# A change to a kernel

A Trainium2 kernel in raw Bass. Each change is traced through the code before it is run; then its result is given, and at the end why.

## The inputs

From the reference program:

~~~python
D_MODEL = 1024
BATCH = 1
SEQ = 256
DEPTH = 2
GRID_W = 64
CTX_LEN = 256
N_EVEN = (DEPTH + 1) // 2
N_ODD = DEPTH // 2
HEAD_DIM = 64
ATTN_HEADS = 8
KV_HEADS = 2
GQA_GROUP = ATTN_HEADS // KV_HEADS
WINDOW = 128
ATTN_BLOCK = 128
ROPE_BASE = 10000.0
GMLP_GROUPS = 8
GMLP_DIM = 64
CHUNK = 128
Q_W = ATTN_HEADS * HEAD_DIM
KV_W = KV_HEADS * HEAD_DIM
A_W = GMLP_GROUPS * GMLP_DIM
IN_W = Q_W + 2 * KV_W + 2 * A_W
MIX_W = Q_W + A_W
POOL_WINDOWS = (2, 4, 8, 16)
POOL_GROUPS = 4
POOL_DIM = D_MODEL // POOL_GROUPS
PEER_HEADS = 8
PEER_NKEYS = 128
PEER_EXPERTS = PEER_NKEYS * PEER_NKEYS
PEER_TOPK = 16
PEER_DKEY = 256
PEER_DHALF = PEER_DKEY // 2
PEER_BLOCK = 128
N_MOD = 6
EPS = 1e-6
N_HEADS = D_MODEL // HEAD_DIM
SB_HEADS = N_HEADS // 4
DIL_HEADS = N_HEADS - SB_HEADS
DIL_PATTERNS = ((128, 1), (512, 4), (2048, 16))
DIL_GROUP_HEADS = DIL_HEADS // len(DIL_PATTERNS)
OUT_WIDTH = (SB_HEADS + DIL_GROUP_HEADS) * HEAD_DIM
BLOCK = 128
N_BUCKETS = 32
D_FF = 2816
def setup_inputs(seed=0):
    out = dict(first_inputs(seed))
    for name, value in second_inputs(seed + 1).items():
        if name != "x":
            out[name + "_2"] = value
    return out
def setup_inputs(seed=0):
    import zlib
    import numpy as np
    out = dict(_drawn_inputs(seed))
    spreads = {}
    factors = {'norm1_g': 3.052,
     'attn_sink': 64.0,
     'gmlp_b_s': 4.895,
     'pool_scale': 5.198,
     'attn_q_norm_2': 8.0,
     'attn_k_norm_2': 8.0,
     'rw_w1_2': 8.0,
     'rw_w2_2': 8.0,
     'rw_a0_2': 2.88,
     'rw_a1_2': 3.211,
     'rw_a2_2': 3.201,
     'rw_kk_2': 28.752,
     'rw_lnx_b_2': 23.297,
     'rw_lnx_g_2': 2.943}
    for name, (base, spread) in spreads.items():
        noise = np.random.default_rng([zlib.crc32(name.encode()), seed]).standard_normal(out[name].shape)
        drawn = base * np.exp(spread * noise) if base else spread * noise
        out[name] = __import__('jax').numpy.asarray(drawn.astype(out[name].dtype))
    for name, factor in factors.items():
        out[name] = (out[name] * factor).astype(out[name].dtype)
    return out
~~~

## The kernel

This version passes the check below. Parts that the changes do not touch are left out, as marked.

~~~python
import contextlib
import numpy as np
import concourse.bass as bass
from concourse import mybir
F32 = mybir.dt.float32
U32 = mybir.dt.uint32
F32R = mybir.dt.float32r
ALU = mybir.AluOpType
ACT = mybir.ActivationFunctionType
AX = mybir.AxisListType.X
P = 128
SEQ = 256
# ... lines 13 to 18 left out
HD = 64
# ... lines 20 to 30 left out
BLK = 256
# ... lines 32 to 36 left out
TRIANGLE = 3 * P
RH = 16
C = 32
CH = P // C
# ... lines 41 to 50 left out
CONST_PARTS = [("ident", P), ("pick", 8), ("after", P), ("lt", P), ("le", P), ("ends", CH), ("iota16", 16),
               ("strict", 3 * P), ("window", NT * 512), ("cos", NT * HD), ("sin", NT * HD)]
def layout_constants():
    t = np.arange(SEQ)
    pi = np.arange(P)
    same = (pi[:, None] // C) == (pi[None, :] // C)
    quarter = HD // 4
    inv = np.power(np.float32(10000.0), -np.arange(quarter, dtype=np.float32) / np.float32(quarter))
    row, col = (t // 64).astype(np.float32), (t % 64).astype(np.float32)
    ar, ac = row[:, None] * inv[None, :], col[:, None] * inv[None, :]
    cos = np.concatenate([np.cos(ar), np.cos(ar), np.cos(ac), np.cos(ac)], 1)
    sin = np.concatenate([-np.sin(ar), np.sin(ar), -np.sin(ac), np.sin(ac)], 1)
    window = np.zeros((SEQ, 512), np.float32)
    window[:, :SEQ] = np.where(np.abs(t[:, None] - t[None, :]) <= 128, 0.0, NEG)
    s = pi % C
    lt, le = s[:, None] < s[None, :C], s[:, None] <= s[None, :C]
    odd = (pi // C % 2 == 1)[:, None]
    chunk_mask = np.where(odd, np.concatenate([le, lt], 1), np.concatenate([lt, le], 1))
    def tiles(a):
        return a.reshape(NT, P, -1).transpose(1, 0, 2).reshape(P, -1)
    parts = {
        "ident": np.eye(P), "pick": pi[:, None] == 16 * np.arange(8)[None, :], "after": (pi[:, None] > pi[None, :]),
        "lt": same & (pi[:, None] < pi[None, :]), "le": same & (pi[:, None] <= pi[None, :]),
        "ends": (pi[:, None] // C) == np.arange(CH)[None, :],
        "iota16": np.broadcast_to(np.arange(16), (P, 16)),
        "strict": np.concatenate([pi[:, None] < t[None, :], pi[:, None] < pi[None, :]], 1),
        "window": tiles(window), "cos": tiles(cos), "sin": tiles(sin),
    }
    consts = np.concatenate([np.asarray(parts[n], np.float32) for n, _ in CONST_PARTS], 1)
    bands = np.zeros((len(POOL_WINDOWS), SEQ, SEQ), np.float32)
    for g, w in enumerate(POOL_WINDOWS):
        lo, hi = np.clip(t - w // 2, 0, SEQ), np.clip(t + w // 2, 0, SEQ)
        inside = (t[:, None] >= lo[None, :]) & (t[:, None] < hi[None, :])
        bands[g] = inside / (hi - lo).astype(np.float32)[None, :] - np.eye(SEQ)
    dist = np.arange(512) - (SEQ - 1)
    half = N_BUCKETS // 2
    large = half + (np.log(np.maximum(dist, 1).astype(np.float32) / half) / np.log(MAX_DISTANCE / half)
                    * (N_BUCKETS - half)).astype(np.int32)
    bucket = np.where(dist < half, dist, np.minimum(large, N_BUCKETS - 1))
    onehot = np.zeros((N_BUCKETS + 1, DIL_GROUPS, 512), np.float32)
    for g, (w, r) in enumerate(DIL_PATTERNS):
        ok = (dist >= 0) & (dist % r == 0) & (dist <= w)
        for j in range(512):
            if ok[j]:
                onehot[bucket[j], g, j] = 1.0 / SCALE
            else:
                onehot[N_BUCKETS, g, j] = 1.0
    chunks = np.concatenate([same & (pi[:, None] > pi[None, :]), chunk_mask, lt, le], 1).astype(np.float32)
    bands = bands.reshape(len(POOL_WINDOWS), NT, P, SEQ).transpose(2, 0, 1, 3).reshape(P, -1)
    return {"consts": np.ascontiguousarray(consts), "chunks": chunks, "bands": np.ascontiguousarray(bands), "onehot": onehot,
            "edge_mask": (pi[None, :] == P - 8 + pi[:, None] // TOPK).astype(np.float32)}
class Count:
    def __init__(self, nc, name):
        self.sem, self.n = nc.alloc_semaphore(name), 0
    def up(self, ins, by=1):
        ins.then_inc(self.sem, by)
        self.n += by
        return self.n
class Kit:
    def __init__(self, nc, dram):
        self.nc, self.dram, self.counts, self.taken = nc, dram, {}, 0
        self.bank = [nc.alloc_psum_tensor(f"bank{i}", [P, 512], F32) for i in range(8)]
        self.step = {e: Count(nc, f"{e}_step") for e in ("dve", "act", "pool")}
    def count(self, name):
        if name not in self.counts:
            self.counts[name] = Count(self.nc, name)
        return self.counts[name]
    def sb(self, name, shape, dt=F32):
        self.taken += 1
        return self.nc.sbuf_tensor(f"{name}_{self.taken}", shape, dt)
    def dve(self, ins):
        self.nc.vector.wait_ge(self.step["dve"].sem, self.step["dve"].up(ins))
    def pool(self, ins):
        self.nc.gpsimd.wait_ge(self.step["pool"].sem, self.step["pool"].up(ins))
    def act(self, ins):
        self.nc.scalar.wait_ge(self.step["act"].sem, self.step["act"].up(ins))
    def roots(self, act, jobs):
        ready, made = self.count("variance_ready"), self.count("root_made")
# ... lines 129 to 134 stand in the diff
    def __init__(self, kit):
        nc = kit.nc
        self.ring = nc.alloc_sbuf_tensor("weight_ring", [P, SLOTS, 2048], F32)
        self.landed = [nc.alloc_semaphore(f"block_landed{i}") for i in range(SLOTS)]
        self.multiplied = nc.alloc_semaphore("block_multiplied")
        self.blocks, self.issued, self.used = [], 0, 0
    def add(self, srcs):
        self.blocks += srcs
    def tile(self, b, kc):
        return self.ring[:, b % SLOTS, :].rearrange("p (k n) -> p k n", k=kc)
    def issue(self, sp, upto):
        for b in range(self.issued, min(upto, len(self.blocks))):
            if b >= SLOTS:
                sp.wait_ge(self.multiplied, b - SLOTS + 1)
            src = self.blocks[b]
            dst = self.tile(b, src.shape[1]) if src.shape[1] * src.shape[2] == 2048 else self.ring[:, b % SLOTS, 0:src.shape[2]].unsqueeze(1)
            sp.dma_start(dst, src).then_inc(self.landed[b % SLOTS], 16)
        self.issued = max(self.issued, min(upto, len(self.blocks)))
    def wait(self, pe, b):
        pe.wait_ge(self.landed[b % SLOTS], 16 * (b // SLOTS + 1))
def bcast(row, n):
    return row.partition_broadcast(P).rearrange("p a n -> p (a n)")
def columns(w):
    return [w[b].rearrange("p (k n) -> p k n", k=KD) for b in range(w.shape[0])]
class ModRows:
    MULTIPLIED = [(0, 2), (0, 4), (1, 1), (1, 0)]
    SUMMED = [(0, 3), (0, 5), (1, 2)]
    LATE = [(1, 3), (1, 4), (1, 5)]
    LINES = MULTIPLIED[0:2] + SUMMED[0:2] + MULTIPLIED[2:] + SUMMED[2:]
    def __init__(self, kit, dram):
        self.kit, self.dram = kit, dram
        self.vectors = self.LINES
        self.chunks = [(l, v, c) for l, v in self.MULTIPLIED for c in range(MOD_CHUNKS)]
        self.halves = len(self.SUMMED) * KD
        self.landed = [kit.count(f"mod_chunk_landed{i}") for i in range(MOD_SLOTS)]
        self.half_landed = [kit.count(n) for n in ("mod_half_landed0", "mod_half_landed1_sb_logw", "mod_half_landed2_sb_after")]
        self.late_landed = self.landed + self.half_landed + [kit.count(n) for n in (
            "columns_landed_late5", "consts_landed_late6", "x_landed_late7")]
        self.multiplied, self.added = kit.count("mod_chunk_multiplied"), kit.count("mod_line_added")
        self.accumulated, self.reduced, self.sum_added = (kit.count(n) for n in (
            "mod_half_accumulated_sb_log", "mod_sum_reduced_sb_kept", "mod_sum_added_quarter_summed"))
        self.biased, self.stored = kit.count("mod_bias_landed"), kit.count("mod_row_stored")
        self.at = {"multiply": 0, "add": 0, "fetch": 0, "accumulate": 0, "half": HALF_SLOTS}
        self.done = []
    def place(self, ring, half_ring, sums, lines, cwide):
        self.ring, self.half_ring, self.sums, self.lines, self.cwide = ring, half_ring, sums, lines, cwide
    def line(self, vector):
        return self.lines[self.LINES.index(vector)]
    def row(self, layer, v):
        return bcast(self.dram["mod_rows"][layer:layer + 1, v * D:(v + 1) * D], D)
    def stored_at(self, vector):
        assert vector in self.done
        return 16 * len(self.done)
    def partial(self, pe, bank, w, c):
        for kk in range(2):
            k = 2 * c + kk
            for j in range(4):
                mm = self.kit.nc.tensor.matmul(bank[32 * j:32 * j + 32, 0:BLK], self.cwide[:, k, :],
                                               w[:, kk, j * BLK:(j + 1) * BLK], start=(k == 0), stop=(k == KD - 1))
        return mm
    def multiply(self, pe, n):
        for b in range(self.at["multiply"], self.at["multiply"] + n):
            v, c = b // MOD_CHUNKS, b % MOD_CHUNKS
            pe.wait_ge(self.landed[b % MOD_SLOTS].sem, 16 * (b // MOD_SLOTS + 1))
            if c == 0 and v >= 1:
                pe.wait_ge(self.added.sem, v)
            self.partial(pe, self.kit.bank[6], self.ring[:, b % MOD_SLOTS, :].rearrange("p (k n) -> p k n", k=2), c) \
                .then_inc(self.multiplied.sem, 1)
        self.at["multiply"] += n
    def reduce(self, pe, i):
        pe.wait_ge(self.accumulated.sem, KD * (i + 1))
        if i:
            pe.wait_ge(self.sum_added.sem, i)
        for j in range(4):
            mm = self.kit.nc.tensor.matmul(self.kit.bank[7][32 * j:32 * j + 32, 0:BLK], self.kit.ones[:, 0:32],
                                           self.sums[:, i % 2, j * BLK:(j + 1) * BLK], start=True, stop=True)
        self.reduced.up(mm)
# ... lines 212 to 299 left out
def opening(kit, dram, rows, bias, xc, hcT, x_hi, x_lo, junk, sc, gains, first_halves):
# ... lines 301 to 313 left out
    with kit.sb("ss", [P, 3, 2 * NT]) as ss, kit.sb("first_rows", [P, 2, BLK]) as part, \
            kit.sb("columns", [P, 5 * KD]) as cols, kit.sb("c_silu", [P, 2, KD]) as cs, nc.Block() as block:
# ... lines 316 to 319 left out
        def _(sp):
            cols_in.up(sp.dma_start(cols[:], dram["columns"]), 16)
            W.issue(sp, 1)
            consts_in.up(sp.dma_start(kit.consts[:], dram["consts"]), 16)
# ... lines 324 to 370 left out
        def _(act):
            act.wait_ge(cols_in.sem, 16)
            siluced.up(nc.scalar.activation(cs[:].rearrange("p v k -> p (v k)"), cols[:, 0:2 * KD], ACT.Silu))
# ... lines 374 to 390 left out
        def _(dve):
# ... lines 392 to 420 left out
            for i in range(2):
                src = kit.bank[7][:, 0:32].rearrange("p (a i j v) -> p a i j v", a=2, i=2, j=4)[:, :, i]
                bias_col = cols[:, 2 * KD:4 * KD].rearrange("p (a j i) -> p a j i", a=2, i=2)[:, :, :, i]
# ... lines 424 to 426 left out
            ready.up(nc.vector.scalar_tensor_tensor(out=gains[:], in0=sc[:, 1], scalar=1.0,
                                                    in1=cols[:, 4 * KD:5 * KD].unsqueeze(2).to_broadcast([P, KD, 2]),
# ... lines 429 to 443 left out
def first_block(kit, dram, rows, vec, bias, shared):
# ... lines 445 to 451 left out
    with contextlib.ExitStack() as stack:
# ... lines 453 to 482 left out
        bank = lambda b: kit.bank[b % 2][:, :].rearrange("p (t n) -> p t n", t=2)
# ... lines 484 to 488 left out
        with nc.Block() as block:
# ... lines 490 to 746 left out
            def _(dve):
# ... lines 748 to 822 left out
                def low_cat(j):
                    T, k = TURNS[j]
                    dve.wait_ge(cat_high.sem, ch0 + j + 1)
                    there = slice(T * P, (T + 1) * P)
                    cat_low.up(nc.vector.tensor_tensor(x_lo[:, k:k + 4, there], kit.bank[TURN_BANKS[j]][:, :].rearrange("p (n t) -> p n t", n=4),
                                                       x_hi[:, k:k + 4, there].bitcast(F32), ALU.subtract))
                def add_gated(j):
                    dve.wait_ge(W.multiplied, b0 + nb + j + 1)
                    cols = slice(j * BLK, (j + 1) * BLK)
                    if j == 0:
                        dve.wait_ge(gate_in.sem, gi0 + 16)
                    ins = nc.vector.tensor_tensor(tmp[:], bank(j), g1[:, cols].unsqueeze(1).to_broadcast([P, NT, BLK]), ALU.mult)
                    projected.up(ins)
                    dve.wait_ge(projected.sem, pr0 + j + 1)
                    kit.dve(nc.vector.tensor_tensor(x[:, :, cols], x[:, :, cols], tmp[:], ALU.add))
# ... lines 838 to 916 left out
def experts(kit, dram, rows, vec, late_bias, shared):
# ... lines 918 to 973 left out
    with kit.sb("rows", [P, ROW_SLOTS, 2 * D]) as ring, kit.sb("keysT", [P, 2, P]) as keysT, \
# ... lines 975 to 1015 left out
        edge_picks = slice((PH - EARLY) * TOPK, PH * TOPK)
# ... lines 1017 to 1093 left out
        def _(pe):
# ... lines 1095 to 1124 left out
            def spread_row(n):
                _, stage, part = SPREAD[n // 2]
                here = slice(32 * (part + n % 2), 32 * (part + n % 2) + 32)
# ... lines 1128 to 1265 left out
        def _(act):
# ... lines 1267 to 1274 left out
            def take_query(q):
# ... lines 1276 to 1282 left out
                here = slice(tiles[0] * P, (tiles[-1] + 1) * P)
# ... lines 1284 to 1322 left out
            for j, (L, hh, T, k, kind) in enumerate(slots):
                n = hh * TOPK + k
                r, eye = slice(0, SHORT if kind == PART else P), kit.ident
                its_dot, its_gate, its_weight = (a[r, T, n:n + 1] for a in (dot, gate, weight))
                if kind == EDGE:
                    e, eye = slice(hh - (PH - EARLY), hh - (PH - EARLY) + 1), mask
# ... lines 1329 to 1450 left out
        def _(dve):
# ... lines 1452 to 1513 left out
            def finish(T, last, factor):
                dve.wait_ge(summed.sem, su0 + last + 1)
                for half, bank in enumerate(sums(last)):
                    cols = slice(half * 512, (half + 1) * 512)
                    made = nc.vector.tensor_tensor(out[:, cols], bank[:, :], factor[:, cols], ALU.mult)
# ... lines 1519 to 1527 left out
            def mix(T):
# ... lines 1529 to 1532 left out
                for i in range(2):
                    cols = slice(i * 512, (i + 1) * 512)
                    made = nc.vector.tensor_tensor(out[:, cols], kit.bank[2 + i][:, :], pool_scale[:, cols], ALU.mult)
# ... lines 1536 to 1552 left out
            for j, (L, hh, T, k, kind) in enumerate(slots):
                s, n = j % ROW_SLOTS, hh * TOPK + k
                r = slice(0, SHORT if kind == PART else P)
# ... lines 1556 to 1699 left out
        for j, (values, indices, data, spare, _) in enumerate(jobs):
# ... lines 1701 to 1730 left out
    def __init__(self, kit, halves, gain, banks, pieces, behind=True):
        self.kit, self.halves, self.gain, self.banks, self.pieces, self.behind = kit, halves, gain, banks, pieces, behind
# ... lines 1733 to 1768 left out
        self.kit.nc.scalar.activation(self.halves.root, self.halves.squares, ACT.Sqrt, scale=1.0 / D, bias=self.kit.eps) \
# ... lines 1770 to 1783 left out
        self.kit, self.halves, self.nb, self.b0 = kit, halves, nb, kit.weights.used
# ... lines 1785 to 1797 left out
        w, hi, _ = self.halves.block(self.kit, g)
# ... lines 1799 to 1803 left out
class FeedForward(SplitBlocks):
# ... lines 1805 to 1842 left out
    def up_products(self, pe, f, reg=None, late=None):
        nc, W, halves = self.kit.nc, self.kit.weights, self.halves
        for v in range(2):
# ... lines 1846 to 1853 left out
            for s, k in order:
# ... lines 1855 to 1859 left out
                cols = slice(s * P, (s + 1) * P)
                nc.tensor.matmul(bank[:, :], w_hi[:, k, cols], halves.pair[:, k, :], start=(k == 0), stop=False, skip_group_check=True)
                mm = nc.tensor.matmul(bank[:, SEQ:2 * SEQ], w_lo[:, k, cols], halves.hi[:, k, :], start=False, stop=(k == KD - 1),
# ... lines 1863 to 1880 left out
        kit, nc = self.kit, self.kit.nc
# ... lines 1882 to 1930 left out
        kit, nc, halves = self.kit, self.kit.nc, self.halves
# ... lines 1932 to 1998 left out
        return self.kit.nc.vector.scalar_tensor_tensor(out=xs, in0=self.kit.bank[4 + 2 * T + half][:, :],
                                                       scalar=self.halves.half[:, T:T + 1], in1=xs, op0=ALU.mult, op1=ALU.add)
def halves_of(kit, stack, shared=()):
# ... lines 2002 to 2050 left out
class Attention:
# ... lines 2052 to 2057 left out
        self.kit, self.halves, self.project = kit, halves, project
# ... lines 2059 to 2095 left out
    def side(self, j):
        return slice(j % 2 * HD, (j % 2 + 1) * HD)
# ... lines 2098 to 2104 left out
        kit = self.kit
# ... lines 2106 to 2146 left out
        bank = self.kit.bank[hh % 2]
        after, ones, ident = (self.steps[:, i] for i in range(3))
# ... lines 2149 to 2162 left out
        bank = self.kit.bank[self.SCORE_BANKS[n % 4]]
# ... lines 2164 to 2167 left out
    def mix(self, pe, n):
# ... lines 2169 to 2172 left out
        for kt in range(NT):
            v_high, v_low = (v[:, kt, g, j // 2 * P:(j // 2 + 1) * P] for v in (self.v_high, self.v_low))
            queries, cols = slice(kt * P, SEQ), slice(kt * SEQ, (kt + 2) * P if kt == 0 else TRIANGLE)
            for i, (v, p) in enumerate(((v_low, p_high), (v_high, p_low), (v_high, p_high))):
                mm = self.kit.nc.tensor.matmul(out[:, queries], v, p[:, cols], start=(g == 0 and kt == 0 and i == 0 and j < 2),
                                               stop=(g == DIL_GROUPS - 1 and kt == NT - 1 and i == 2), skip_group_check=True)
        mm.then_inc(self.mixed.sem, 1)
    def stick_mix(self, pe):
        for hh in range(SB_HEADS):
            pe.wait_ge(self.exped.sem, self.at["exped"] + 8 + hh + 1)
            out = self.kit.bank[1][self.side(hh), hh // 2 * SEQ:(hh // 2 + 1) * SEQ]
            for kt in range(NT):
                cols = slice(0, SEQ) if kt == 0 else slice(SEQ, TRIANGLE)
                mm = self.kit.nc.tensor.matmul(out[:, kt * P:SEQ], self.sb_v[:, kt, hh * HD:(hh + 1) * HD], self.lg[:, hh, cols],
# ... lines 2187 to 2233 left out
    def cat_parts(self, which):
        parts = [(self.kit.bank[1], slice(0, P), slice(0, 2))] if which else [(self.kit.bank[(4, 6)[j]], self.side(j), slice(2, 4)) for j in range(2)]
        return [(bank[a, :].rearrange("p (c n) -> p c n", c=2), self.c_high[a, cols], self.c_low[a, cols]) for bank, a, cols in parts]
    def make_cat_high(self, act, which):
        act.wait_ge(self.mixed.sem, self.at["mixed"] + 12 + which)
        for source, high, _ in self.cat_parts(which):
# ... lines 2240 to 2245 left out
        nc, kit = self.kit.nc, self.kit
# ... lines 2247 to 2252 left out
        nc, kit = self.kit.nc, self.kit
# ... lines 2254 to 2259 left out
        nc, kit = self.kit.nc, self.kit
# ... lines 2261 to 2279 left out
        nc, kit = self.kit.nc, self.kit
# ... lines 2281 to 2289 left out
        self.kit.nc.vector.scalar_tensor_tensor(out=lg, in0=z, scalar=0.0, in1=lg, op0=ALU.max, op1=ALU.add).then_inc(self.softened.sem, 1)
# ... lines 2291 to 2567 left out
def time_mix(kit, dram, out):
    sb = kit.sb
    with sb("R", [P, NT, D]) as R:
        with sb("K", [P, NT, D]) as K, sb("V", [P, NT, D]) as V, sb("A", [P, NT, D]) as A, \
                sb("KK", [P, NT, D]) as KK, sb("G", [P, NT, D]) as G, sb("bonus", [P, NT, RH]) as bonus, \
                sb("chunk_decay", [P, KD, NT, CH]) as PC:
# ... lines 2574 to 2746 left out
def wkv(kit, dram, R, K, V, A, KK, L, G, wide_in, rows, chunks, Kd, turned1, twa, tgb, st, bonus, PC):
    nc, W = kit.nc, kit.weights
    CT, NS, HALF = NT * CH, NT * RH, 8 * HD
    rate = float(np.exp(-0.5))
    chunk = lambda c: slice(c * C, (c + 1) * C)
    other = lambda c: chunk(c + 1 - c % 2 * 2)
    pair = lambda c: slice(c // 2 * 2 * C, c // 2 * 2 * C + 2 * C)
    side = lambda hh: slice(hh % 2 * HD, (hh % 2 + 1) * HD)
    cols = lambda hh: slice(hh * HD, (hh + 1) * HD)
    by_tile = lambda a: a.rearrange("p (t n) -> p t n", t=NT)
    slot = lambda i: W.ring[:, (i + SLOTS // 2) % SLOTS, :]
    up, down, before, rest = (by_tile(slot(i)) for i in (3, 1, 2, 0))
# ... lines 2759 to 2787 left out
    within, within_out, kv, kv_out = (kit.count(n) for n in ("within_made", "within_copied", "kv_made", "kv_copied"))
    made, made_act, made_dve = kit.count("w_made"), kit.count("w_copied_act"), kit.count("w_copied_dve")
    read, filled, written, grown, shown = (kit.count(n) for n in ("state_read", "u_filled", "state_products", "state_grown", "state_shown"))
    shared, drained, first_done = kit.count("u_shared"), kit.count("shares_drained"), kit.count("first_tile_done")
    with kit.sb("arT", [P, NT, 2 * KD, 5, C]) as arT, \
# ... lines 2793 to 2827 left out
        steps = [(n, n // CH, n % CH) for n in range(CT)]
        @block.sync
        def _(sp):
# ... lines 2831 to 2833 left out
            for T in range(NT):
                sp.wait_ge(within_out.sem, 4 * (T + 1))
                sp.wait_ge(masked_k.sem, 2 * NT)
                for c in range(CH):
# ... lines 2838 to 2846 left out
            sp.wait_ge(grown.sem, 2 * (CT - 1))
            W.issue(sp, W.used + SLOTS)
        @block.tensor
        def _(pe):
# ... lines 2851 to 2857 left out
            for T in range(NT):
                tokens = slice(T * P, (T + 1) * P)
                for i in range(2):
                    half = slice(i * 512, (i + 1) * 512)
                    for rows_of, bank in ((slice(0, 64), 4), (slice(64, P), 0)):
# ... lines 2863 to 2889 left out
            def grams(T, keys, j, bank, columns_of):
                for half in range(2):
                    wait_placed(pe, j, half)
                for hh in range(RH):
                    for c in range(CH):
                        mm = nc.tensor.matmul(kit.bank[bank + hh % 2][chunk(c), hh // 2 * 2 * C:(hh // 2 + 1) * 2 * C],
                                              keys[T][side(hh), hh // 2, chunk(c)], columns_of(T, hh, c), start=True, stop=True)
                    if hh // 2 == KD - 1:
                        grams_made.up(mm)
            for j in range(4):
                flip(j)
            grams(0, BT, 2, 0, first_a)
            flip(4)
            flip(5)
            pe.wait_ge(innered.sem, 4)
            grams(1, BT, 5, 2, first_a)
            flip(6)
            grams(0, KT, 6, 6, block_of)
            flip(7)
            pe.wait_ge(masked_a.sem, 2)
            grams(1, KT, 7, 0, block_of)
            pe.wait_ge(masked_a.sem, 4)
            for q in range(4):
                if q == 2:
                    for half in range(2):
                        wait_placed(pe, 7, half)
                summed.up(nc.tensor.matmul(kit.bank[2 + q][:, :], chunks[:, 0:P], quarter(L, q), start=True, stop=True))
            pe.wait_ge(exped.sem, 11)
            for k in range(KD):
                for T in range(NT):
                    n = (k * NT + T) * CH
                    mm = nc.tensor.matmul(kit.bank[2][:, n:n + CH], L[:, T, k * P:(k + 1) * P], kit.ends, start=True, stop=True)
            summed.up(mm)
            pe.wait_ge(exped.sem, 15)
            for T in range(NT):
                pe.wait_ge(masked_k.sem, 2 * T + 2)
                for half in range(2):
                    for hh in range(8 * half, 8 * half + 8):
                        for c in range(CH):
                            mm = nc.tensor.matmul(kit.bank[own_banks[T][c % 2 * 2 + half]][pair(c), hh % 8 * HD:(hh % 8 + 1) * HD],
                                                  GK[chunk(c), T * RH + hh, :], V[chunk(c), T, cols(hh)],
                                                  start=True, stop=True, tile_position=(c * C, c // 2 * 2 * C))
                    within.up(mm)
            for T in range(NT):
                pe.wait_ge(k_state.sem, T + 1)
                pe.wait_ge(within_out.sem, 4 * (T + 1))
                for hh in range(RH):
                    for c in range(CH):
                        mm = nc.tensor.matmul(kit.bank[own_banks[T][c]][side(hh), hh // 2 * HD:(hh // 2 + 1) * HD], K[chunk(c), T, cols(hh)],
                                              V[chunk(c), T, cols(hh)], start=True, stop=True, tile_position=(c * C, hh % 2 * HD))
                kv.up(mm)
            def w2(T, b, halves=(0, 1)):
                for half in halves:
                    for hh in range(8 * half, 8 * half + 8):
                        for c in range(CH):
                            mm = nc.tensor.matmul(kit.bank[b + half][chunk(c), hh % 8 * HD:(hh % 8 + 1) * HD],
                                                  inv[chunk(c), T * RH + hh, :], own(c)[chunk(c), T, cols(hh)], start=True, stop=True,
                                                  tile_position=(c * C, c * C))
                    made.up(mm)
            def w1(T, chunks_of, b):
                for hh in range(RH):
                    for i, c in enumerate(chunks_of):
                        mm = nc.tensor.matmul(kit.bank[b + i][side(hh), hh // 2 * C:(hh // 2 + 1) * C], KK[chunk(c), T, cols(hh)],
                                              inv[chunk(c), T * RH + hh, :], start=True, stop=True,
                                              tile_position=(c * C, hh % 2 * HD))
                made.up(mm)
            def write(T, c):
                for g in range(2):
                    if (T, c) == (0, 0):
                        pe.wait_ge((made_act, made_dve)[g].sem, 1)
                    else:
                        pe.wait_ge(filled.sem, 4 * (T * CH + c - 1) + 2 * g + 2)
                    for hh in range(8 * g, 8 * g + 8):
                        mm = nc.tensor.matmul(kit.bank[4 + g][side(hh), hh % 8 // 2 * HD:(hh % 8 // 2 + 1) * HD], A[chunk(c), T, cols(hh)],
                                              WU[chunk(c), T, cols(hh)], start=True, stop=True, tile_position=(c * C, hh % 2 * HD))
                    written.up(mm)
            def carry(half):
                nc.tensor.matmul(kit.bank[6 + half][:, :], kit.ident, GV[:, 1, half * HALF:(half + 1) * HALF], start=True, stop=True)
            def share(T, half, chunks_of):
                for hh in range(8 * half, 8 * half + 8):
                    for c in chunks_of:
                        mm = nc.tensor.matmul(kit.bank[6 + half][chunk(c), hh % 8 * HD:(hh % 8 + 1) * HD],
# ... lines 2972 to 2977 stand in the diff
            w1(0, range(CH), 0)
            pe.wait_ge(a_state.sem, NT)
            write(0, 0)
            for n, T, c in steps[1:]:
                if n == 1:
                    pe.wait_ge(made_act.sem, 3)
                    pe.wait_ge(made_dve.sem, 3)
                if n == CH:
                    pe.wait_ge(made_act.sem, 5)
                    pe.wait_ge(made_dve.sem, 5)
                if n == CH + 2:
# ... lines 2989 to 3001 stand in the diff
                    pe.wait_ge(made_act.sem, n + 2)
                    pe.wait_ge(made_dve.sem, n + 2)
                    w1(1, (0, 1) if n == 2 else (2, 3), 6)
                if n == CH:
                    pe.wait_ge(made_act.sem, 6)
                    pe.wait_ge(made_dve.sem, 6)
                if n in (CH, CH + 1):
                    share(0, n - CH, range(CH))
                if n < CT - 1:
                    write(T, c)
                if n == 1:
                    w2(1, 6, (1,))
            pe.wait_ge(drained.sem, 2)
            pe.wait_ge(own_in.sem, 16 * CT)
            for half in range(2):
                carry(half)
                share(1, half, range(CH - 1))
            pe.wait_ge(filled.sem, 4 * (CT - 1))
            for half in range(2):
                share(1, half, (CH - 1,))
            pe.wait_ge(innered.sem, 6)
            pe.wait_ge(late_in.sem, 16 * 7)
            pe.wait_ge(shown.sem, 4 * (CT - 1))
            for i in range(2):
                half = slice(i * 512, (i + 1) * 512)
                for T in range(NT):
                    nc.tensor.matmul(kit.bank[2 * T + i][:, :], tg[:, T * P:(T + 1) * P], g2[:, half], start=True, stop=False)
                for j in range(4):
                    to = slice(j % 2 * 64, j % 2 * 64 + 64)
                    mm = nc.tensor.matmul(kit.bank[j // 2 * 2 + i][to, :], tgb[32 * j:32 * j + 32, :], g2b[32 * j:32 * j + 32, half],
                                          start=False, stop=True, tile_position=(32 * j, j % 2 * 64))
                outer.up(mm)
        @block.scalar
        def _(act):
            def exps(dst, T, banks, sign, first):
                for i in range(2):
                    act.wait_ge(summed.sem, first + i)
                    exped.up(nc.scalar.activation(quarter(dst, 2 * T + i), kit.bank[banks + i][:, :], ACT.Exp, scale=sign * rate))
            act.wait_ge(inner.sem, 2)
            innered.up(nc.scalar.activation(twa[0:64, :], kit.bank[0][0:64, 0:SEQ], ACT.Tanh))
            innered.up(nc.scalar.activation(twa[64:P, :], kit.bank[1][64:P, 0:SEQ], ACT.Copy))
            for m, dst in enumerate((L, A)):
                for T in range(NT):
                    act.wait_ge(biased.sem, 4 * T + 2 * m + 2)
                    rated.up(nc.scalar.activation(dst[:, T], dst[:, T], ACT.Sigmoid))
            def place_next(n):
                for _ in range(n):
                    j, half = on_act[len(did)]
                    did.append((j, half))
                    act.wait_ge(turned.sem, 2 * j + half + 1)
                    place(nc.scalar.copy, placed, j, half)
            did = []
            def exp_before(T):
                act.wait_ge(biased.sem, 8 + 2 * T + 2)
                exped.up(nc.scalar.activation(before[:, T], before[:, T], ACT.Exp, scale=-rate))
            act.wait_ge(biased.sem, 10)
            exps(up, 0, 4, -1.0, 1)
            exps(down, 0, 4, 1.0, 1)
            exp_before(0)
            act.wait_ge(biased.sem, 12)
            exps(up, 1, 6, -1.0, 3)
            act.wait_ge(inner.sem, 4)
            innered.up(nc.scalar.copy(tg[:], kit.bank[2][:, 0:SEQ]))
            innered.up(nc.scalar.copy(tgb[:], kit.bank[3][:, 0:64]))
            place_next(2)
            exps(down, 1, 6, 1.0, 3)
            place_next(2)
            exp_before(1)
            place_next(len(on_act) - 4)
            for T in range(NT):
                exps(rest, T, 2 + 2 * T, -1.0, 5 + 2 * T)
            act.wait_ge(summed.sem, 9)
            exped.up(nc.scalar.activation(PC[:].rearrange("p k t c -> p (k t c)"), kit.bank[2][:, 0:KD * CT], ACT.Exp, scale=-rate))
            for T in range(NT):
                for half in range(2):
                    act.wait_ge(within.sem, 2 * T + half + 1)
                    for i, dst in enumerate((XE, XO)):
                        within_out.up(nc.scalar.copy(dst[:, T, half * HALF:(half + 1) * HALF],
                                                     kit.bank[own_banks[T][2 * i + half]][:, :]))
            for n, T, c in steps:
                act.wait_ge(kv.sem, T + 1)
                kv_out.up(nc.scalar.copy(KV[:, n], kit.bank[own_banks[T][c]][:, :]))
            act.wait_ge(a_state.sem, NT)
            def evacuate(n, dst, src):
                act.wait_ge(made.sem, n)
                made_act.up(nc.scalar.copy(dst, src))
            evacuate(1, WU[:, 0, 0:HALF], kit.bank[6][:, :])
            for c in (0, 2):
                evacuate(3, w1_part(0, c), by_pair(c))
            act.wait_ge(cleared.sem, 3)
            for n, T, c in steps[1:]:
                for g in range(2 if n < CT - 1 else 0):
                    act.wait_ge(grown.sem, 2 * n - 1 + g)
# ... lines 3095 to 3106 left out
                if n in (CH, CH + 1):
                    i = n - CH
# ... lines 3109 to 3118 left out
        def _(dve):
# ... lines 3120 to 3130 left out
            for T in range(NT):
                for m, dst in enumerate((L, A)):
                    for i in range(2):
                        half = slice(i * 512, (i + 1) * 512)
# ... lines 3135 to 3197 left out
            def grow(n):
                for g in range(2):
# ... lines 3200 to 3202 left out
                    grown.up(tt(S[:, 4 * g:4 * g + 4], KVp[:, n, 4 * g:4 * g + 4],
# ... lines 3204 to 3216 left out
            dve.wait_ge(kv_out.sem, CT)
# ... lines 3218 to 3245 left out
            def apply_gate(T):
                for i in range(2):
                    half = slice(i * 512, (i + 1) * 512)
# ... lines 3249 to 3254 left out
            for i in range(2):
                h = slice(i * HALF, (i + 1) * HALF)
# ... lines 3257 to 3266 left out
        def _(pool):
# ... lines 3268 to 3273 left out
            pool.wait_ge(kv_out.sem, CT)
            for n in range(1, CT - 1):
                for g in range(2):
                    a = slice(4 * g, 4 * g + 4)
# ... lines 3278 to 3282 left out
                if n in (CH - 1, CH):
                    pool.wait_ge(late_in.sem, 16 * 7)
                    kit.pool(gtt(V[:, n - CH + 1], V[:, n - CH + 1], ln[:, 1], ALU.add))
                if n == CH + 1:
                    pool.wait_ge(shown.sem, 4 * (CH - 1))
# ... lines 3288 to 3291 left out
def mix_out_to_end(kit, dram, R, out):
# ... lines 3293 to 3299 left out
    with contextlib.ExitStack() as stack:
# ... lines 3301 to 3311 left out
        with nc.Block() as block:
            @block.sync
            def _(sp):
# ... lines 3315 to 3317 left out
                for q, piece in enumerate(QUARTERS):
                    T, half = piece[0][0], q // 2
                    cols = slice(half * 512, (half + 1) * 512)
                    sp.wait_ge(added.sem, a0 + q + 1)
                    stored.up(sp.dma_start(out[0, T * P:(T + 1) * P, cols], x[:, T, cols]), 16)
# ... lines 3323 to 3347 left out
                blocks.make_high(act, 0)
                for j, (T, k) in enumerate(jobs):
                    act.wait_ge(turned.sem, t0 + j + 1)
                    nc.scalar.copy(place(r_hi, T, k), source(j)).then_inc(high.sem, 1)
                for b in range(1, 4):
                    blocks.make_high(act, b)
                layer.make_high(act, 0)
                layer.make_high(act, 1)
                turn.make_high(act, range(KD))
                for T in range(NT):
                    turn.square(act, T, junk)
                turn.root(act)
                layer.activate(act)
            @block.vector
            def _(dve):
                def add(b):
                    dve.wait_ge(W.multiplied, blocks.b0 + b + 1)
                    c = slice(b * BLK, (b + 1) * BLK)
                    nc.vector.tensor_tensor(x[:, :, c], x[:, :, c], kit.bank[4 + b][:, :].rearrange("p (t n) -> p t n", t=2), ALU.add) \
                        .then_inc(turn.added.sem, 1)
                blocks.make_low(dve, 0)
                for j, (T, k) in enumerate(jobs):
                    dve.wait_ge(high.sem, i0 + j + 1)
                    nc.vector.tensor_tensor(place(r_lo, T, k), source(j), place(r_hi, T, k).bitcast(F32), ALU.subtract).then_inc(low.sem, 1)
                for b in range(1, 4):
                    blocks.make_low(dve, b)
                    add(b - 1)
                layer.make_low(dve, 0)
                turn.make_low(dve, range(4))
                add(3)
                layer.make_low(dve, 1)
                turn.make_low(dve, range(4, KD))
                turn.invert(dve)
                layer.place_factor(dve)
                layer.hide(dve)
                for q in range(4):
                    layer.add(dve, q).then_inc(added.sem, 1)
def plan_weights(W, dram):
    W.add([dram["mod_w"][0, v, c].rearrange("p (k n) -> p k n", k=2) for v in range(2) for c in range(MOD_CHUNKS)])
    blocks = columns(dram["attn_in_w"][0])
    W.add([blocks[i] for i in IN_ORDER])
    W.add(columns(dram["attn_out_w"][0]))
    W.add(columns(dram["peer_w_q"][0]))
    W.add([dram["edge_mask"].rearrange("p (o n) -> p o n", o=1)])
    W.add([dram["bands"].rearrange("p (k n) -> p k n", k=KD)])
    W.add([dram["pool_w"].rearrange("p (k n) -> p k n", k=KD)])
    W.add([dram["norm_rows"].rearrange("p (o n) -> p o n", o=1)])
    W.add(columns(dram["peer_w_q"][1]))
    W.add(ffn_blocks(dram, 0, 0))
    blocks = columns(dram["attn_w_in_2"][0])
    W.add([blocks[i] for i in ATTENTION_ORDER])
    wo = dram["attn_w_out_2"][0].rearrange("(k p) n -> p k n", p=P)
    W.add([wo[:, :, 0:512], wo[:, :, 512:1024]])
    W.add(ffn_blocks(dram, 0, 1))
    W.add(ffn_blocks(dram, 1, 0))
    for n in ("rw_wr_2", "rw_wk_2", "rw_wv_2"):
        W.add(columns(dram[n][0]))
    W.add(columns(dram["rw_wo_2"][0]))
    W.add(ffn_blocks(dram, 1, 1))
def build(nc, dram, out):
    kit = Kit(nc, dram)
    kit.x = nc.alloc_sbuf_tensor("x_res", [P, NT, D], F32)
    kit.h = nc.alloc_sbuf_tensor("h", [P, NT, D], F32)
    kit.hT = nc.alloc_sbuf_tensor("hT", [P, KD, SEQ], F32)
    kit.ones = nc.alloc_sbuf_tensor("ones", [P, P], F32)
    kit.eps = nc.alloc_sbuf_tensor("eps", [P, 1], F32)[:]
    kit.gains = nc.alloc_sbuf_tensor("gain_columns", [P, 7, KD], F32)
    kit.consts = nc.alloc_sbuf_tensor("const_table", [P, sum(n for _, n in CONST_PARTS)], F32)
    at = {}
    o = 0
    for name, n in CONST_PARTS:
        at[name] = kit.consts[:, o:o + n]
        o += n
    kit.pick = at["pick"]
    kit.ident, kit.after, kit.lt, kit.le, kit.ends, kit.iota16 = (at[n] for n in ("ident", "after", "lt", "le", "ends", "iota16"))
    kit.strict = at["strict"]
# ... lines 3424 to 3429 stand in the diff
    with kit.sb("halves_a", [P, 2, 2048], F32R) as halves_a, kit.sb("halves_b", [P, 2, 2048], F32R) as halves_b:
        shared = (halves_a, halves_b)
        with kit.sb("vectors", [P, 4, D]) as vec:
            with kit.sb("c_wide", [P, KD, 32]) as cwide:
                bias = dram["mod_bias"].rearrange("j (v n) -> j v n", n=BLK)
                with kit.sb("mod_ring", [P, MOD_SLOTS, KD * BLK]) as ring, kit.sb("half_ring", [P, HALF_SLOTS, D]) as half_ring, \
                        kit.sb("mod_line", [P, 3, BLK]) as line:
                    early = vec[:, 0, :].rearrange("p (s n) -> p s n", n=BLK)
                    sums = kit.hT[:].rearrange("p k n -> p (k n)").rearrange("p (a n) -> p a n", a=2)
                    rows.place(ring, half_ring, sums, [early[:, v] for v in range(4)] + [line[:, v] for v in range(3)], cwide)
                    first_block(kit, dram, rows, vec, [(early[0:P:32, :, :], early[:], bias[:, 0:4]),
                                                       (line[0:P:32, :, :], line[:], bias[:, 4:7])], shared)
                experts(kit, dram, rows, vec, bias[:, 7:10], shared)
        second_block_start(kit, dram, shared)
    time_mix(kit, dram, out)
BLOCKED = ["attn_in_w", "attn_out_w", "peer_w_q", "ffn_w_gate_2", "ffn_w_up_2", "attn_w_in_2", "rw_wr_2", "rw_wk_2",
           "rw_wv_2", "rw_wo_2"]
INPUTS = ["x", "ctx", "mod_w", "mod_b", "norm1_g", "norm2_g", "attn_in_w", "attn_out_w", "attn_sink",
          "gmlp_w_s", "gmlp_b_s", "pool_w", "peer_w_q", "final_g",
          "ffn_w_gate_2", "ffn_w_up_2", "ffn_w_down_2", "mix_norm_2", "rel_bias_2", "attn_w_in_2",
          "attn_w_out_2", "rw_w0_2", "rw_a0_2", "rw_g2_2", "rw_kk_2", "rw_ka_2", "rw_rk_2", "rw_wr_2", "rw_wk_2",
          "rw_wv_2", "rw_wo_2", "rw_lnx_g_2", "rw_lnx_b_2"]
def kernel(**inputs):
    import numpy as _np
    import concourse.bacc as _bacc
    from concourse.bass_utils import run_bass_kernel_spmd as _run
    nc = _bacc.Bacc("TRN2", target_bir_lowering=False, num_devices=1)
    arrays, dram = {}, {}
    for name in INPUTS:
        a = inputs[name]
        if name == "mod_w":
            a = a.reshape(2, MOD_CHUNKS, 2, P, N_MOD, D).transpose(0, 4, 1, 3, 2, 5).reshape(2, N_MOD, MOD_CHUNKS, P, 2 * D)
        elif name in BLOCKED:
            a = a.reshape(a.shape[:-2] + (KD, P, a.shape[-1] // BLK, BLK))
            a = _np.moveaxis(a, -2, -4).swapaxes(-3, -2).reshape(a.shape[:-4] + (-1, P, KD * BLK))
        elif name == "pool_w":
            a = a.reshape(KD, P, BLK).transpose(1, 0, 2).reshape(P, KD * BLK)
        elif name == "ffn_w_down_2":
            a = a.reshape(a.shape[:-2] + (FF_BLOCKS, 2, P, D)).swapaxes(-3, -2).reshape(a.shape[:-2] + (FF_BLOCKS, P, 2 * D))
        a = _np.ascontiguousarray(a)
        arrays[f"in_{name}"] = a
        dram[name] = nc.dram_tensor(f"in_{name}", a.shape, mybir.dt.from_np(a.dtype), kind="ExternalInput").ap()
    rows = _np.concatenate([inputs["peer_down"], inputs["peer_up"]], axis=-1).reshape(-1, 2 * D)
    arrays["in_peer_rows"] = rows
    dram["peer_rows"] = nc.dram_tensor("in_peer_rows", rows.shape, F32, kind="ExternalInput").ap()
    vectors = _np.concatenate([inputs["c"].reshape(-1), inputs["c_ctx"], inputs["mod_b"][0, 0:2 * D], inputs["norm1_g"][0]])
    order = ModRows.LINES + ModRows.LATE
    arrays["in_peer_keysT"] = _np.ascontiguousarray(inputs["peer_sub_keys"].transpose(0, 3, 1, 2))
    dram["peer_keysT"] = nc.dram_tensor("in_peer_keysT", arrays["in_peer_keysT"].shape, F32, kind="ExternalInput").ap()
    bias = _np.stack([inputs["mod_b"][l, v * D:(v + 1) * D].reshape(4, BLK) for l, v in order], 1)
    arrays["in_mod_bias"] = _np.ascontiguousarray(bias.reshape(4, -1))
    dram["mod_bias"] = nc.dram_tensor("in_mod_bias", arrays["in_mod_bias"].shape, F32, kind="ExternalInput").ap()
    arrays["in_columns"] = _np.ascontiguousarray(vectors.reshape(-1, P).T)
    dram["columns"] = nc.dram_tensor("in_columns", arrays["in_columns"].shape, F32, kind="ExternalInput").ap()
    side_by_side = lambda a: a.reshape(KD, P, -1).transpose(1, 0, 2).reshape(P, -1)
    arrays["in_low_rank"] = _np.concatenate(
        [side_by_side(inputs["rw_w1_2"][0]), side_by_side(inputs["rw_a1_2"][0]),
         _np.concatenate([inputs["rw_w2_2"][0], inputs["rw_a2_2"][0]], 0)], 1)
    arrays["in_low_rank_g"] = _np.ascontiguousarray(side_by_side(inputs["rw_g1_2"][0]))
    arrays["in_mixT"] = _np.ascontiguousarray(inputs["rw_mix_2"].reshape(6 * KD, P).T)
    gains = _np.concatenate([inputs["ffn_norm_2"].reshape(-1), inputs["mix_norm_2"].reshape(-1), inputs["final_g"]])
    arrays["in_gain_columns"] = _np.ascontiguousarray(gains.reshape(-1, P).T)
    arrays["in_pool_rows"] = _np.ascontiguousarray(inputs["pool_scale"].reshape(2, D // 2))
    norm_rows = _np.zeros((4, 32, D // 2), _np.float32)
    norm_rows[:, 0] = _np.concatenate([inputs["norm1_g"][1], inputs["norm2_g"][1]]).reshape(4, D // 2)
    arrays["in_norm_rows"] = norm_rows.reshape(P, D // 2)
    heads = _np.stack([_np.tile(inputs[n].reshape(-1), 2) for n in ("attn_q_norm_2", "attn_k_norm_2")], 1)
    arrays["in_head_gains"] = _np.ascontiguousarray(heads)
    for name in ("low_rank", "low_rank_g", "mixT", "gain_columns", "pool_rows", "norm_rows", "head_gains"):
        dram[name] = nc.dram_tensor(f"in_{name}", arrays[f"in_{name}"].shape, F32, kind="ExternalInput").ap()
    for name, a in layout_constants().items():
        arrays[f"in_{name}"] = a
        dram[name] = nc.dram_tensor(f"in_{name}", a.shape, F32, kind="ExternalInput").ap()
    for name, shape, dt in (("bias_scratch", (DIL_HEADS, 512), F32), ("mod_rows", (2, N_MOD * D), F32), ("edge_h", (8, D), F32),
                            ("edge_idx", (3, 8, TOPK), U32), ("edge_gate", (3, 8, TOPK), F32)):
        dram[name] = nc.dram_tensor(name, shape, dt, kind="Internal").ap()
# ... lines 3506 to 3509 left out
~~~

## The check

Each version is built for the chip and then run in the instruction-level simulator with its race detector on. The run must end, and the outputs must be finite and agree with the reference within bounds. A version can fail by a data race, a semaphore race, a deadlock, NaN or inf, wrong values, a read of memory that it has not written, or a refusal by the build. The simulator fills memory that was never written with NaN and refuses most reads of bytes that still belong to an earlier tile. The race detector takes semaphore waits and drains, with what follows from them, as order. Queue order serves between TensorE's matmuls and transposes, except in the row-tile case below; on another engine it does not order a compute instruction's write after an earlier compute instruction's read, whatever the distance. It also counts as data races, when nothing orders them, two engines on one PSUM bank and 32-partition quadrant, reads included; two matmuls from different row tiles of one tiling mode into one bank and quadrant; and two Pool instructions in which different Q7 cores both read or both write the same 16 partitions, the cores being counted from each operand's start partition. A wait on an engine's compute instruction covers its earlier compute instructions. Most reads of SBUF or PSUM bytes last written under another tensor's name are refused, padding included.

## Change 1, to the kernel above

~~~diff
--- before.py
+++ after.py
@@ -129,6 +129,9 @@
         for i, (dst, src) in enumerate(jobs):
             act.wait_ge(ready.sem, made.n + 1)
             made.up(self.nc.scalar.activation(dst, src, ACT.Sqrt))
+    def keep_clock(self, bank, times, cols=slice(0, 512)):
+        for _ in range(times):
+            self.nc.tensor.matmul(bank[:, cols], self.busy[:, 0:P], self.busy[:, cols], start=True, stop=True)
     def load(self, eng, dst, src, slow=False):
         self.count("loaded").up(eng.dma_start(dst, src, allow_slow_non_contiguous=slow), 16)
 class Weights:
@@ -2972,6 +2975,8 @@
                                               GA[chunk(c), T * RH + hh, C:], WU[chunk(c), T, cols(hh)],
                                               start=(T == 0), stop=True, tile_position=(c * C, c * C), skip_group_check=True)
                 shared.up(mm)
+            pe.wait_ge(kv_out.sem, CH)
+            kit.keep_clock(kit.bank[2], 8)
             pe.wait_ge(kv_out.sem, CT)
             pe.wait_ge(solved.sem, 1)
             w2(0, 6)
@@ -2989,13 +2994,16 @@
                     pe.wait_ge(made_act.sem, 6)
                     pe.wait_ge(made_dve.sem, 6)
                 for g in range(2):
-                    pe.wait_ge(grown.sem, 2 * n - 1 + g)
                     if n >= 2:
                         pe.wait_ge(shown.sem, 4 * (n - 2) + 2 * g + 2)
+                    if g == 0:
+                        kit.keep_clock(kit.bank[0], 3, slice(256, 512))
+                    pe.wait_ge(grown.sem, 2 * n - 1 + g)
                     for hh in range(8 * g, 8 * g + 8):
                         mm = nc.tensor.matmul(kit.bank[2 * g + hh % 2][pair(c), hh % 8 // 2 * HD:(hh % 8 // 2 + 1) * HD],
                                               block_of(T, hh, c), S[side(hh), hh // 2, :], start=True, stop=True)
                     read.up(mm)
+                kit.keep_clock(kit.bank[4], 3, slice(256, 512))
                 if n == 1:
                     w2(1, 6, (0,))
                 if n in (2, 3):
@@ -3424,6 +3432,7 @@
     kit.window = at["window"].rearrange("p (t n) -> p t n", t=NT)
     kit.cos = at["cos"].rearrange("p (t n) -> p t n", t=NT)
     kit.sin = at["sin"].rearrange("p (t n) -> p t n", t=NT)
+    kit.busy = kit.consts[:, P + 8:P + 8 + 2 * P].bitcast(mybir.dt.bfloat16)
     kit.weights = Weights(kit)
     plan_weights(kit.weights, dram)
     rows = ModRows(kit, dram)
~~~

### Trace

1. The hunks in order.
 - `keep_clock(bank, times, cols)` issues full-array matmuls with operands from `self.busy`, `start=True, stop=True`.
 - In `wkv`'s PE stream: a new `pe.wait_ge(kv_out.sem, CH)`, then 8 matmuls over all of bank 2.
 - In the step loop, the `shown` wait moves before the `grown` wait. Between them, for g == 0, stand 3 matmuls into bank 0, columns 256:512.
 - After each state read, 3 matmuls go into bank 4, columns 256:512.
 - `build` sets `kit.busy`, a bf16 view of `consts`.

2. Is `kit.busy` a legal and written operand? Columns P+8 = 136 to 392 are 256 fp32 words, exactly "after" and "lt" (128 each, following "ident" 128 and "pick" 8). As bf16 that is 512 columns. fp32 0 and 1 split into 0x0000 and 0x3F80, so all values are finite. `busy[:, 0:P]` is a 128x128 stationary and `busy[:, cols]` at most 512 moving columns; the output is fp32 within one 2 KiB bank. The bytes come from `sp.dma_start(kit.consts[:], dram["consts"])` in the opening, under the same tensor name. PE already reads `kit.ends` from that DMA before these matmuls. The operand closes.

3. First filler: bank 2 after `kv_out >= 4`. ACT copies KV in step order, so CH = 4 means all four `own_banks[0]` banks are evacuated. Does bank 2 belong to T = 0? The definition of `own_banks` is left out. The printed waits narrow it. `grams(1, KT, 7, 0, ...)` fills banks 0 and 1, and T = 0's within products wait only for `masked_k >= 2`, which points to T = 0 staying off banks 0 and 1. T = 1's within products do not wait for T = 0's copies, so the two sets look disjoint and T = 1 takes 0, 1 and two more. Bank 2 in T = 0 fits this and the chosen threshold, but membership is not shown.

4. Other users of bank 2 then: the PC exponential read it and made `exped` 15, for which PE waited before the within products. The next writer is `w1(0, range(CH), 0)`, after `kv_out >= CT`, with `start=True`. Nothing accumulates there, so the filler value is dead. The DVE solve lines are left out.

5. Bank 0 filler, n = 1. `w1` wrote columns 0:256 of banks 0 to 3 (8 x 32). ACT evacuates c = 0, 2 after its WU half, making 3. PE waits `made_act >= 3` and `made_dve >= 3` before the filler, so those readers are finished. No state read has used bank 0 yet.

6. Bank 0 filler, n = 4. Step 3's state read put its g = 0 half in banks 0 and 1, columns 0:256. The readers are the fill and the show. PE's own `write(0, 3)` at step 3 waited `filled >= 4*2+4 = 12`, all of step 3's fills. The moved wait asks `shown >= 4*2+2 = 10`, step 3's first half for g = 0. Both precede the filler; `grown` concerns banks 4 and 5, so it is not needed for bank 0.
 At n = 7, `write` at n = 6 waited `filled >= 24` and shown is 22; the same conclusion holds.

7. Does swapping the waits make a semaphore race? Both waits still precede the read, and their values are unchanged. The show increments lie among left-out lines; if one engine issues them in g order the early wait is exact. No printed line shows two engines sharing that half.

8. Bank 4 filler. At n = 1, `write(0, 0)` put 4 x 64 = 256 columns into bank 4. The reader is `grow`, whose `grown.up(tt(S..., KVp...` adds into S; its remaining operand is cut off. PE waited `grown >= 1` and `>= 2` just before. At n = 4 it is 7 and 8, at n = 7 it is 13 and 14. `write(T, c)` of the same step comes after the filler and overwrites columns 0:256 with `start=True`. After n = 7, the printed PE tail uses banks 0 to 3, 6 and 7.

9. Do fillers harm live accumulation? The Trainium skill's PSUM page says `first_mm` clears bits over the whole bank and quadrants, not data. Bank 0 and bank 4 products all use `start=True`, so cleared bits matter to none. The groups that accumulate use banks 6 and 7 (`share` after `carry`) and, at the tail, banks 0 to 3 after the last bank 0 filler.

10. Row tiles. Fillers span all 128 rows, while the reads use 64-row tiles and writes 32-row tiles. These are different tiling modes, whereas the collision the PSUM page measured is between row tiles of one mode. The TensorE page has matmuls start and complete in program order, and the fillers' columns 256:512 are disjoint from the live 0:256.

11. Deadlock: `kv_out >= 4` depends on `kv` for T = 0, queued earlier on PE. The `shown` wait needs step n-1's read, also queued earlier, so exchanging the two waits adds no cycle.

12. The riskiest access is bank 2 at `kv_out >= CH`, resting on the unseen `own_banks`. Bank 0 closes by `filled` plus `shown`, and bank 4 by `grown`, given the cut operand. The forecast is a pass; the residual failure would be a PSUM data race.

Verdict before the run: it passes the check (chance of passing: 82 in 100).

### Result

The version passed the check. It also gave the right result on a Trainium2 chip.

## Why change 1 passed

A near version failed with a data race:

~~~text
PsumBankConflict: PSUM bank conflict (core 0): DVE READ(bank5) and the earlier PE WRITE(bank5) both use PSUM bank 5, partitions 0-31, and nothing orders them: the earlier instruction is PE instruction #8453 and engine DVE is only synchronized with PE instructions through #8450.
Prior Instruction I-20039 :  PE Matmult out=[dt.float32@bank5_set+256:[[512, 128], [1, 256]]] in=[dt.bfloat16@const_table_set+528:[[4408, 128], [1, 256]], dt.bfloat16@const_table_set+272:[[4408, 128], [1, 128]]] start_tensor_calc=True stop_tensor_calc=True tile_size=(128, 128) tile_position=(0, 0) 
[cut]
~~~

From that version to this one:

~~~diff
--- before.py
+++ after.py
@@ -2995,7 +2995,9 @@
                     pe.wait_ge(made_dve.sem, 6)
                 for g in range(2):
-                    pe.wait_ge(grown.sem, 2 * n - 1 + g)
                     if n >= 2:
                         pe.wait_ge(shown.sem, 4 * (n - 2) + 2 * g + 2)
+                    if g == 0:
+                        kit.keep_clock(kit.bank[0], 3, slice(256, 512))
+                    pe.wait_ge(grown.sem, 2 * n - 1 + g)
                     for hh in range(8 * g, 8 * g + 8):
                         mm = nc.tensor.matmul(kit.bank[2 * g + hh % 2][pair(c), hh % 8 // 2 * HD:(hh % 8 // 2 + 1) * HD],
@@ -3016,5 +3018,4 @@
                 if n < CT - 1:
                     write(T, c)
-                    kit.keep_clock(kit.bank[5], 3, slice(256, 512))
                 if n == 1:
                     w2(1, 6, (1,))
~~~

The easiest break is a filler in a bank that DVE reads. `write(T, c)` fills bank 4+g; `grow` then likely reads it, after waiting on `written` (its wait and its last operand are left out). The bank 4 filler stands after the read loop, whose two waits `pe.wait_ge(grown.sem, 2 * n - 1 + g)` reach 2n. Thus both grows of the previous products have ended; up to n = 6 the next `write` follows the filler, and its completion covers the filler too. At n = 7 no `write` follows, and the printed rest of the PE stream leaves bank 4 alone.

The near version issued `kit.keep_clock(kit.bank[5], 3, slice(256, 512))` after `write(T, c)`, behind `written.up(mm)`. Its message fits: DVE was synchronized through #8450, the filler is #8453 at bank 5 offset 256, three instructions later, exactly `times` = 3. The DVE read is likely `grow` for g = 1. Columns 256:512 against 0:256 do not help. The deciding rule, in the message and the Trainium skill's PSUM page, goes by bank and quadrant, not address.

In bank 0, the `made_act` and `made_dve` waits come before the filler at n = 1, and from n = 2 on the earlier `write`'s `filled` waits and the moved `shown` wait do; the fill and show lines are left out.

The trace in hindsight. The forecast was right. Step 8 decided it: `grown` 1 and 2, 7 and 8, 13 and 14 at n = 1, 4, 7 recount correctly, and the filler precedes the same step's `write` up to n = 6. Step 8's sentence on that `write` does not hold at n = 7, where `if n < CT - 1` skips it; its next sentence, on the PE tail, covers that step. Step 3 is false in "wait only for `masked_k >= 2`": PE also waits `exped` 15 first, as step 4 itself says; the bank inference survives, since the printed `exped` activations do not read banks 0 and 1. Steps 3, 4 and 12 rest on the unseen `own_banks`, steps 6 and 7 on left-out fill and show lines, step 8 on the cut `grow` operand. The pass settles these for the checker's run, and the correct chip result agrees for values. The message confirms step 2's operand: bf16 offset 272 is word 136.

To carry over. When filler matmuls are put into a PSUM bank that another engine reads, check that they come after a wait on that reader and before the increment that releases the next read; unused columns of the same bank give no protection.
